# A change to a kernel

A Trainium2 kernel in Tile. Each change is traced through the code before it is run; then its result is given, and at the end why.

## The inputs

From the reference program:

~~~python
D_MODEL = 1024
BATCH = 1
SEQ = 2048
DEPTH = 2
DEC_BATCH = 8
DEC_SEQ = 4
PAST_LEN = 4096
PAGE_SIZE = 128
N_MIXERS = 2
N_ATTN_LAYERS = (DEPTH + N_MIXERS - 1) // N_MIXERS
N_RWKV_LAYERS = DEPTH // N_MIXERS
N_META = 16
RMS_EPS = 1e-6
A_HEADS = 16
A_KV_HEADS = 4
A_GROUP = A_HEADS // A_KV_HEADS
A_HEAD_DIM = 64
A_WIDTH = A_HEADS * A_HEAD_DIM
A_KV_WIDTH = A_KV_HEADS * A_HEAD_DIM
WINDOW = 128
BLOCK = 128
N_BUCKETS = 32
MAX_DISTANCE = 128
R_HEAD_DIM = 64
R_HEADS = D_MODEL // R_HEAD_DIM
R_WIDTH = R_HEADS * R_HEAD_DIM
DECAY_LORA = 64
ICLR_LORA = 64
GN_EPS = 64e-5
N_SHIFT_MIX = 6
kernel_name = "hybrid_swa_sink_rwkv7_step"
_drawn_inputs = setup_inputs
def setup_inputs(seed: int = 0) -> dict:
    key = jax.random.key(seed)
    ks = jax.random.split(key, 32)
    nrm = jax.random.normal
    f32 = jnp.float32
    NA, NR = N_ATTN_LAYERS, N_RWKV_LAYERS
    return {
        "x_prompt": nrm(ks[0], (BATCH, SEQ, D_MODEL), f32),
        "x_sample": nrm(ks[1], (DEC_BATCH, DEC_SEQ, D_MODEL), f32),
        "cache_win_k": nrm(ks[2], (NA, DEC_BATCH, min(WINDOW, PAST_LEN), A_KV_HEADS, A_HEAD_DIM), f32),
        "cache_win_v": nrm(ks[3], (NA, DEC_BATCH, min(WINDOW, PAST_LEN), A_KV_HEADS, A_HEAD_DIM), f32),
        "state_wkv": 0.3 * nrm(ks[4], (NR, DEC_BATCH, R_HEADS, R_HEAD_DIM, R_HEAD_DIM), f32),
        "state_shift": nrm(ks[5], (NR, DEC_BATCH, D_MODEL), f32),
        "meta_tokens": nrm(ks[6], (N_META, D_MODEL), f32),
        "rel_bias_table": 0.5 * nrm(ks[7], (N_BUCKETS, A_HEADS), f32),
        "norm_gain": 1.0 + 0.05 * nrm(ks[8], (DEPTH, D_MODEL), f32),
        "final_gain": 1.0 + 0.05 * nrm(ks[9], (D_MODEL,), f32),
        "attn_w_in": nrm(ks[10], (NA, D_MODEL, 2 * A_WIDTH + 2 * A_KV_WIDTH), f32) * D_MODEL ** -0.5,
        "attn_sinks": 0.5 * nrm(ks[11], (NA, A_HEADS), f32),
        "attn_w_out": nrm(ks[12], (NA, A_WIDTH, D_MODEL), f32) * A_WIDTH ** -0.5,
        "rwkv_mu": jax.random.uniform(ks[13], (NR, N_SHIFT_MIX, D_MODEL), f32),
        "rwkv_w_in": nrm(ks[14], (NR, 4, D_MODEL, R_WIDTH), f32) * D_MODEL ** -0.5,
        "rwkv_w0": -1.0 + 0.5 * nrm(ks[15], (NR, R_WIDTH), f32),
        "rwkv_w1": nrm(ks[16], (NR, D_MODEL, DECAY_LORA), f32) * D_MODEL ** -0.5,
        "rwkv_w2": 0.5 * nrm(ks[17], (NR, DECAY_LORA, R_WIDTH), f32) * DECAY_LORA ** -0.5,
        "rwkv_a0": 0.5 * nrm(ks[18], (NR, R_WIDTH), f32),
        "rwkv_a1": nrm(ks[19], (NR, D_MODEL, ICLR_LORA), f32) * D_MODEL ** -0.5,
        "rwkv_a2": 0.5 * nrm(ks[20], (NR, ICLR_LORA, R_WIDTH), f32) * ICLR_LORA ** -0.5,
        "rwkv_k_k": 0.85 + 0.05 * nrm(ks[21], (NR, R_WIDTH), f32),
        "rwkv_k_a": 1.0 + 0.05 * nrm(ks[22], (NR, R_WIDTH), f32),
        "rwkv_r_k": 0.1 * nrm(ks[23], (NR, R_HEADS, R_HEAD_DIM), f32),
        "rwkv_ln_gamma": 1.0 + 0.05 * nrm(ks[24], (NR, R_WIDTH), f32),
        "rwkv_ln_beta": 0.02 * nrm(ks[25], (NR, R_WIDTH), f32),
        "rwkv_w_out": nrm(ks[26], (NR, R_WIDTH, D_MODEL), f32) * R_WIDTH ** -0.5,
    }
def setup_inputs(seed=0):
    import zlib
    import numpy as np
    out = dict(_drawn_inputs(seed))
    spreads = {}
    factors = {'attn_sinks': 8.0, 'rwkv_k_k': 4.482, 'rwkv_ln_gamma': 2.707, 'rwkv_ln_beta': 6.633}
    for name, (base, spread) in spreads.items():
        noise = np.random.default_rng([zlib.crc32(name.encode()), seed]).standard_normal(out[name].shape)
        drawn = base * np.exp(spread * noise) if base else spread * noise
        out[name] = __import__('jax').numpy.asarray(drawn.astype(out[name].dtype))
    for name, factor in factors.items():
        out[name] = (out[name] * factor).astype(out[name].dtype)
    return out
~~~

## The kernel

This version passes the check below. Parts that the changes do not touch are left out, as marked.

~~~python
import math
from contextlib import ExitStack
import numpy as np
import concourse.bass as bass
import concourse.tile as tile
from concourse import mybir
from concourse._compat import with_exitstack
F32 = mybir.dt.float32
F16 = mybir.dt.float16
I32 = mybir.dt.int32
AF = mybir.ActivationFunctionType
ALU = mybir.AluOpType
AX = mybir.AxisListType
PSUM = bass.MemoryType.PSUM
DRAM = bass.MemoryType.DRAM
P = 128
D = 1024
KC = 8
# ... lines 19 to 24 left out
def tile_hybrid_step(ctx: ExitStack, tc: tile.TileContext, a, o, c):
    nc = tc.nc
    v_, s_, g_, t_ = nc.vector, nc.scalar, nc.gpsimd, nc.tensor
# ... lines 28 to 31 left out
    def act(out, in_, func=AF.Identity, **kw):
        s_.activation(out=out, in_=in_, func=func, **kw)
    def tt(e, out, in0, in1, op):
        e.tensor_tensor(out=out, in0=in0, in1=in1, op=op)
    def stt(out, in0, scalar, in1, op0, op1):
        v_.scalar_tensor_tensor(out=out, in0=in0, scalar=scalar, in1=in1, op0=op0, op1=op1)
    def dma(out, in_):
        nc.sync.dma_start(out=out, in_=in_)
    cst = ctx.enter_context(tc.tile_pool(name="cst", bufs=1))
    dram = ctx.enter_context(tc.tile_pool(name="dram", bufs=1, space=DRAM))
    dramr = ctx.enter_context(tc.tile_pool(name="dramr", bufs=3, space=DRAM))
# ... lines 43 to 72 left out
        g_.tensor_scalar(out=ms[:n], in0=ssq[:n], scalar1=1.0 / D, scalar2=1e-6, op0=ALU.mult, op1=ALU.add)
# ... lines 74 to 101 left out
    with ExitStack() as ph:
        wp = ph.enter_context(tc.tile_pool(name="w0", bufs=1))
        cs = ph.enter_context(tc.tile_pool(name="c0", bufs=1))
        wk = ph.enter_context(tc.tile_pool(name="wk0", bufs=1))
        pd = ph.enter_context(tc.tile_pool(name="pd0", bufs=2, space=PSUM))
        pa = ph.enter_context(tc.tile_pool(name="pa0", bufs=1, space=PSUM))
# ... lines 108 to 131 left out
                    ps = pd.tile([P, 4, n], F32, name="pd", tag="pd")
# ... lines 133 to 152 left out
        fps = pd.tile([P, 512], F32, name="pd", tag="pd")
# ... lines 154 to 165 left out
            bps = pd.tile([P, 4, P], F32, name="pd", tag="pd")
# ... lines 167 to 170 left out
        v_.tensor_scalar(out=sinks, in0=sinks, scalar1=8.0, scalar2=None, op0=ALU.mult)
# ... lines 172 to 179 left out
        def project(b, x):
# ... lines 181 to 185 left out
            ps = pd.tile([P, 2, nb], F32, name="pd", tag="pd")
# ... lines 187 to 191 left out
            for t in blocks[b]:
                n, off = ntok(t), place[t][1]
                vt = wk.tile([P, 256], F32, name="vt", tag="vt", bufs=6)
                ps = pd.tile([P, 512], F32, name="pd", tag="pd")
# ... lines 196 to 204 left out
                ps = pd.tile([P, len(gs), nb], F32, name="pd", tag="pd")
# ... lines 206 to 214 left out
                ps = pd.tile([P, len(gs), nb], F32, name="pd", tag="pd")
# ... lines 216 to 223 left out
        def softmax(s, rows, nh, w, sk):
# ... lines 225 to 229 left out
            es = wk.tile([P, 16], F32, name="es", bufs=3)
# ... lines 231 to 243 left out
        def attend(t, kpair, koff, kprev, poff, vt, vprev, qp, gT, off):
            for gi in range(2):
                oT = pa.tile([P, 4, P], F32, name="oT", tag="oT", bufs=1)
                for half in range(2):
                    kv, hs = gi * 2 + half, slice(half * 64, half * 64 + 64)
                    sc = pa.tile([P, 4, P], F32, name="sc", tag="sc", bufs=2)
# ... lines 250 to 277 left out
        def meta_attend(y0):
            om = pa.tile([P, 8, 32], F32, name="oT", tag="oT", bufs=1)
            for kv in range(4):
                hs, gi = slice((kv % 2) * 64, (kv % 2) * 64 + 64), kv // 2
                ps = pa.tile([P, 4, P], F32, name="sc", tag="sc", bufs=2)
# ... lines 283 to 297 left out
        def sample_attend(y0):
# ... lines 299 to 324 left out
            ktm = pa.tile([P, 4, P], F32, name="sc", tag="sc", bufs=2)
# ... lines 326 to 332 left out
            for b in range(NB):
# ... lines 334 to 340 left out
                ps = pa.tile([P, 512], F32, name="sc", tag="sc", bufs=2)
                v_.memset(ps[:, :160], 0.0)
                for kv in range(4):
                    hs, gi = slice((kv % 2) * 64, (kv % 2) * 64 + 64), kv // 2
# ... lines 345 to 350 left out
            for b in range(NB):
# ... lines 352 to 359 left out
                for kv in range(4):
                    hs, gi = slice((kv % 2) * 64, (kv % 2) * 64 + 64), kv // 2
# ... lines 362 to 400 left out
        ktm = pa.tile([P, 4, P], F32, name="sc", tag="sc", bufs=2)
# ... lines 402 to 404 left out
        v_.tensor_copy(out=kt_o.rearrange("p (i c) -> p i c", i=2), in_=ktm[:, 0:2, :])
# ... lines 406 to 408 left out
    with ExitStack() as ph:
        wp = ph.enter_context(tc.tile_pool(name="w1", bufs=1, reuse_waits="tile"))
        cs = ph.enter_context(tc.tile_pool(name="c1", bufs=1, reuse_waits="tile"))
        wk = ph.enter_context(tc.tile_pool(name="wk1", bufs=1, reuse_waits="tile"))
        big = ph.enter_context(tc.tile_pool(name="big1", bufs=4, reuse_waits="tile"))
        pd = ph.enter_context(tc.tile_pool(name="pd1", bufs=5, space=PSUM, reuse_waits="tile"))
        pm = ph.enter_context(tc.tile_pool(name="pm1", bufs=2, space=PSUM, reuse_waits="tile"))
        pl = ph.enter_context(tc.tile_pool(name="pl1", bufs=1, space=PSUM, reuse_waits="tile"))
        rw = [a["rwkv_w_in"][0, i].rearrange("(kc p) e -> p kc e", p=P) for i in range(4)]
        def out_rows(kp, ch):
            cols = slice(ch * 512, ch * 512 + 512)
            res = []
            for u in range(2):
                i = 2 * kp + u
                h = 8 * (i // 4) + (i % 4)
                for half in range(2):
                    hh = h + 4 * half
# ... lines 426 to 437 left out
        def stage1(b):
# ... lines 439 to 442 left out
            for t in blocks[b]:
# ... lines 444 to 454 left out
                    ps = pd.tile([P, 512], F32, name="pd", tag="pd")
# ... lines 456 to 463 left out
                for hf in range(2):
# ... lines 465 to 468 left out
                    hs = slice(hf * 4, hf * 4 + 4)
# ... lines 470 to 483 left out
        def delta(b, xn):
# ... lines 485 to 487 left out
            if b > 0:
                tt(g_, dx, xn[:, :, 0:nb], xc, ALU.subtract)
            else:
# ... lines 491 to 495 left out
                g_.memset(dx[:, :, 0:1], 0.0)
# ... lines 497 to 519 left out
        def mix_pair(m, xn, dx, nb):
            parts = []
            for q2 in range(2):
                pr_ = wk.tile([P, 2, 2, 2, nb], F16, name="xpr", tag="xpr", bufs=3)
# ... lines 524 to 534 left out
        for b in range(nblk):
# ... lines 536 to 548 left out
            lsp = wk.tile([P, 2, nb], F16, name="lsp", tag="lsp", bufs=1)
# ... lines 550 to 557 left out
            for m, wts, dst in ((0, w_r, r_d), (1, w_kk, k_d)):
                prs = mix_pair(m, xn, dx, nb)
                xsel = lambda kc, part: prs[kc // 4][:, (kc // 2) % 2, part, kc % 2, :]
                for i0 in range(0, 8, G):
                    gs = list(range(i0, min(i0 + G, 8)))
                    ps = pd.tile([P, len(gs), nb], F32, name="pd", tag="pd")
# ... lines 564 to 573 left out
            for t in blocks[b]:
                n, off = ntok(t), place[t][1]
                res = big.tile([P, 2, 8, 64], F32, name="resv", tag="big")
                for ch in range(2):
                    ps = pd.tile([P, 512], F32, name="pd", tag="pd")
                    dense_xs(ps[:n], lambda kc, part: w_vv[ch * 4 + kc // 2][:, kc % 2, part, :],
                             lambda kc, part: prs[kc // 4][:, (kc // 2) % 2, part, kc % 2, off:off + n])
                    act(res[:n, :, 4 * ch:4 * ch + 4, :], ps[:n].rearrange("p (g e d) -> p e g d", e=2, d=64), scale=1.0 / WSC)
                dma(v_d[t].rearrange("n e x -> n (e x)"), res[:n].rearrange("p e g d -> p (e g d)"))
    with ExitStack() as ph:
# ... lines 584 to 593 stand in the diff
            return x
        w2h = cs.tile([P, 2, D], F16, name="w2h")
        w2l = cs.tile([66, 2, D], F16, name="w2l")
        bst = wk.tile([1, 2, D], F32, name="bst", tag="L", bufs=nbuf["L"])
        for q, (wn, bn) in enumerate((("rwkv_w2", "rwkv_w0"), ("rwkv_a2", "rwkv_a0"))):
            st = wk.tile([P, D], F32, name="w2st", tag="L", bufs=nbuf["L"])
# ... lines 600 to 606 left out
        bsp = wk.tile([1, 2, 2, D], F16, name="bsp", tag="L", bufs=nbuf["L"])
# ... lines 608 to 612 left out
        v_.tensor_scalar(out=k_k, in0=k_k, scalar1=-1.0, scalar2=None, op0=ALU.mult)
        k_a = vec("k_a", "rwkv_k_a")
        k_b = cs.tile([P, KC, 1], F32, name="k_b")
        v_.tensor_scalar(out=k_b, in0=k_a, scalar1=-0.5, scalar2=1.0, op0=ALU.mult, op1=ALU.add)
        k_h = cs.tile([P, KC, 1], F32, name="k_h")
        v_.tensor_scalar(out=k_h, in0=k_a, scalar1=0.5, scalar2=None, op0=ALU.mult)
        rk = cs.tile([P, KC, 1], F32, name="rk")
        dma(rk[:, :, 0], a["rwkv_r_k"][0].rearrange("(g e) d -> (e d) g", e=2))
        sel = cs.tile([P, KC, 32], F32, name="sel")
        dma(sel, c["headsel"])
        rsel = cs.tile([P, KC, 32], F32, name="rsel")
        tt(v_, rsel, sel, rk.broadcast_to([P, KC, 32]), ALU.mult)
        fold = cs.tile([P, 16], F32, name="fold")
        dma(fold, c["fold"])
        smk = cs.tile([P, 64], F32, name="smk")
# ... lines 628 to 633 stand in the diff
        dma(rst, c["reset"])
        rst0 = cs.tile([P, 4 * 32], F16, name="rst0")
        dma(rst0, c["reset0"])
        l2s = []
        for i in range(2):
            l2 = cs.tile([66, 2, P], F16, name=f"l2_{i}")
            g_.memset(l2[64:66], 1.0)
            l2s.append(l2)
        lng = cs.tile([P, 2, 8, 64], F32, name="lng")
        lnb = cs.tile([P, 2, 8, 64], F32, name="lnb")
        rwg = a["rwkv_w_in"][0, 3].rearrange("(kc p) e -> p kc e", p=P)
        w_g = []
        def late_consts():
            for dst, key in ((lng, "rwkv_ln_gamma"), (lnb, "rwkv_ln_beta")):
                gv = a[key].rearrange("o (g e d) -> o e g d", e=2, d=64)
                for e in range(2):
                    dma(dst[:, e], gv[:, e].broadcast_to([P, 8, 64]))
            for ch in range(2):
                for kp in range(4):
                    w_g.append(load_block(cs, wk, "L", [(whole, rwg[:, 2 * kp:2 * kp + 2, ch * 512:(ch + 1) * 512])],
                                          [2, 512], f"wgg{ch}{kp}", bufs=nbuf["L"]))
        HS = [(0, slice(0, 64)), (1, slice(64, 128))]
        OS = [slice(64, 128), slice(0, 64)]
        LSs = []
        for i in range(4):
            ls = cs.tile([P, 2, KC, 64], F32, name=f"LS_{i}")
# ... lines 660 to 665 stand in the diff
        def begin(idx, t, off, n, kind):
            u = Unit()
            u.idx, u.t, u.off, u.n, u.kind = idx, t, off, n, kind
            u.nch = n // 32
            u.np = (u.nch + 1) // 2
            u.cols = slice(off, off + n)
            u.hn, u.hb, u.Z, u.LS = [], [], [], [None, None]
            return u
        def head_sums(u, selt, x, hs):
            hp = pz.tile([P, 512], F32, name="pz", tag="pz")
            for i in range(4):
                mm(hp[32 * i:32 * i + 32, :u.n], selt[:, hs.start + i, :], x[:, i, :], True, True)
            hq = wk.tile([P, P], F32, name="hq", tag="hq", bufs=4)
            act(hq[:, :u.n], hp[:, :u.n])
            return hq
        def decay(u, half):
            n, nch, t = u.n, u.nch, u.t
# ... lines 683 to 689 stand in the diff
            u.r = r = wk.tile([P, 4, n], F32, name="r", tag="r", bufs=1)
            dma(r, r_d[t][:, hs, u.cols])
            u.k = k = wk.tile([P, 4, n], F32, name="k", tag="k", bufs=nbuf["k"])
            dma(k, k_d[t][:, hs, u.cols])
            W = 33 if u.kind != "s" else 32
            lw = wk.tile([P, 4, nch, W], F32, name="lw", tag="lw", bufs=1)
            u.aa = aa = wk.tile([P, 4, n], F32, name="aa", tag="aa", bufs=1)
            if u.kind != "s":
                g_.memset(lw[:, :, :, 0], 0.0)
            Pt = lw[:, :, :, W - 32:W]
            for q in range(2):
                ps = pz.tile([P, 4, n], F32, name="pz", tag="pz")
                for j in range(4):
                    gc = slice((half * 4 + j) * P, (half * 4 + j + 1) * P)
                    mm(ps[:, j, :], w2h[:, q, gc], u.l1[:, q, :], True, False)
# ... lines 705 to 708 left out
            mask = rst0 if u.kind == "s" else rst[:, :4 * nch * 33]
# ... lines 710 to 713 left out
            if u.kind == "s":
# ... lines 715 to 720 left out
                v_.tensor_copy(out=u.pe[:, hs], in_=lw[:, :, 0, 3:32:4])
            else:
                Pp = lw[:, :, :, 0:32]
                v_.tensor_copy(out=u.pe[:, hs, :nch], in_=Pt[:, :, :, 31])
            kk = wk.tile([P, 4, n], F32, name="kk", tag="kk", bufs=1)
            tt(v_, kk, k, k_k[:, hs].broadcast_to([P, 4, n]), ALU.mult)
            sq = wk.tile([P, 4, n], F32, name="sq", tag="tmp", bufs=2)
            act(sq, kk, AF.Square)
            u.hn.append(head_sums(u, sel, sq, hs))
            BK = wk.tile([P, 4, 4, 64], F32, name="BK", tag="BK", bufs=nbuf["BK"])
            u.BK.append(BK)
            tmp = wk.tile([P, 4, n], F32, name="tmp", tag="tmp", bufs=2)
            stt(tmp, aa, 1.0, ip, ALU.add, ALU.mult)
            stt(BK[:, :, :nch, 0:32], c32(kk), -0.5, c32(tmp), ALU.mult, ALU.mult)
            for j in range(4):
                gr = half * 4 + j
                act(aa[:, j, :], aa[:, j, :], scale=k_h[:, gr, :], bias=k_b[:, gr, :])
            for c2 in range(u.np):
                w = min(2, nch - 2 * c2)
                cr = slice(2 * c2, 2 * c2 + w)
                for e, es in HS:
                    av = u.L[c2][es, e, :w, hs, :].rearrange("p c g x -> p g c x")
                    tt(v_, av[:, :, :, 0:32], c32(kk)[es, :, cr], Pp[es, :, cr], ALU.mult)
                    tt(v_, av[:, :, :, 32:64], c32(r)[es, :, cr], Pt[es, :, cr], ALU.mult)
        def scores(u, half):
            n, nch = u.n, u.nch
            hs = slice(half * 4, half * 4 + 4)
            kh, BK = u.k, u.BK[half]
            tt(v_, kh, u.aa, kh, ALU.mult)
            tt(v_, BK[:, :, :nch, 32:64], c32(kh), c32(u.ip), ALU.mult)
# ... lines 751 to 761 stand in the diff
            if u.kind != "m":
                rkh = wk.tile([P, 4, n], F32, name="rkh", tag="tmp", bufs=2)
                tt(v_, rkh, u.r, kh, ALU.mult)
                u.hb.append(head_sums(u, rsel, rkh, hs))
        def norms(u):
            n, nch = u.n, u.nch
# ... lines 768 to 780 stand in the diff
                    mm(bps[:n, :16], u.hb[i][:, :n], fold, i == 0, i == 1)
                u.bont = wk.tile([P, 16], F32, name="bont", tag="bont", bufs=3)
# ... lines 783 to 811 stand in the diff
            XT = wk.tile([P, 16, 32], F32, name="XT", tag="XT", bufs=1)
            for j in range(31):
                cc, w = j // 2 + 1, 31 - j
                tt(g_, XT[:, :cc, :w], LA[:, j:j + 1, j + 1:].broadcast_to([P, cc, w]),
                   X[:, :cc, j:j + 1].broadcast_to([P, cc, w]), ALU.mult)
                tt(g_, X[:, :cc, j + 1:], X[:, :cc, j + 1:], XT[:, :cc, :w], ALU.add)
# ... lines 818 to 836 stand in the diff
                scores(u, half)
                if half == 0:
                    yield
# ... lines 840 to 853 stand in the diff
            w = min(2, u.nch - 2 * c2)
            u.LS[c2] = [LSs[(LScount[0] + cc) % 4] for cc in range(w)]
# ... lines 856 to 862 stand in the diff
                for cc in range(w):
                    for e in range(2):
                        act(u.LS[c2][cc][OS[e], e, hs, :], ps[cc * 64:cc * 64 + 64, :, e, :])
        def solve(u, ch, Z, RU, R0s):
            for i in range(4):
                for gh in range(2):
                    for e in range(2):
                        q = slice(quad(e, gh), quad(e, gh) + 32)
                        mm(RU[q, 1, i, :], u.TT[q, ch, i, :], R0s[q, i, :], True, True)
            for gh in range(2):
                for e in range(2):
                    b0, q0 = OS[e].start, quad(e, gh)
                    act(Z[b0:b0 + 32, e, gh * 4:gh * 4 + 4, :], RU[q0:q0 + 32, 1])
        def chain(u, ch):
            Z, L, LS = u.Z[ch], u.L[ch // 2][:, :, ch % 2], u.LS[ch // 2][ch % 2]
            RU = pr.tile([P, 2, 4, 64], F32, name="RU", tag="RU", bufs=1)
            for i in range(4):
                for gh in range(2):
                    for e in range(2):
                        gr, q0 = gh * 4 + i, quad(e, gh)
                        mm(RU[q0:q0 + 32, 0, i, :], L[:, e, gr, 0:32], Z[:, e, gr, :], True, True)
            if ch + 1 < u.nch:
                Zn = new_Z(u, ch + 1)
                u.Z.append(Zn)
            elif u.next is not None:
                Zn = new_Z(u.next, 0)
# ... lines 889 to 895 stand in the diff
            for gr in range(KC):
                for e, es in HS:
                    mm(Sp[es, gr, :], LS[:, e, gr, :], Z[:, e, gr, :], True, True)
            if Zn is None:
                u.S = wk.tile([P, KC, 64], F32, name="S", tag="tmp", bufs=2)
                tt(v_, u.S, Sp, u.pe[:, :, ch:ch + 1].broadcast_to([P, KC, 64]), ALU.mult)
            else:
# ... lines 903 to 909 stand in the diff
                        mm(u.Y[e][32 * ch:32 * ch + 32, gr, :], u.L[ch // 2][:, e, ch % 2, gr, 32:64],
                           u.Z[ch][:, e, gr, :], True, True)
        def sample_chain(u):
            sw = a["state_wkv"][0].rearrange("(bp b2) (g e) v k -> b2 v g bp e k", b2=2, e=2)
# ... lines 914 to 920 stand in the diff
                    for e in range(2):
                        dma(sl[b2 * 64:b2 * 64 + 64, :, e], sw[b2, :, gr, :, e])
                ps = pz.tile([P, 4, P], F32, name="pz", tag="pz")
                for bp in range(4):
                    t_.transpose(out=ps[:, bp, :], in_=sl[:, bp].rearrange("p e k -> p (e k)"), identity=ident)
                ST = wk.tile([P, NB, 64], F32, name="ST", tag="gt", bufs=nbuf["gt"])
                act(ST.rearrange("p b v -> p (b v)"), ps.rearrange("p a b -> p (a b)"))
                return ST
            for gr in range(KC):
# ... lines 930 to 932 left out
                for e, es in HS:
                    for b in range(NB):
                        av = Am[es, b].rearrange("p (x t) -> p x t", x=2)[:, :, 4 * b:4 * b + 4]
                        v_.tensor_copy(out=av, in_=L[es, e, gr].rearrange("p (x t) -> p x t", x=2)[:, :, 4 * b:4 * b + 4])
                ps = pz.tile([P, 512], F32, name="pz", tag="pz")
                for b in range(NB):
                    for e, es in HS:
                        mm(ps[es, 0:64], Am[es, b, :], ST[es, b, :], b == 0, b == NB - 1)
                for e, es in HS:
                    q0 = quad(e, gr // 4)
                    act(R0s[q0:q0 + 32, gr % 4, :], ps[e * 64:e * 64 + 32, 0:64])
# ... lines 944 to 946 left out
            RU = pr.tile([P, 2, 4, 64], F32, name="RU", tag="RU", bufs=1)
            for gr in range(KC):
                for e in range(2):
                    q0 = quad(e, gr // 4)
                    mm(RU[q0:q0 + 32, 0, gr % 4, :], L[OS[e], e, gr, 0:32], Z[OS[e], e, gr, :], True, True)
            tt(v_, R0s, R0s, RU[:, 0], ALU.add)
            solve(u, 0, Z, RU, R0s)
            u.Y = []
            for e in range(2):
                ps = pz.tile([P, KC, 64], F32, name="pz", tag="pz")
                for gr in range(KC):
                    mm(ps[0:32, gr, :], L[OS[e], e, gr, 32:64], Z[OS[e], e, gr, :], True, True)
                tt(v_, ysum[:, e], ysum[:, e], ps[0:32], ALU.add)
                u.Y.append(ysum[:, e])
            yield
            u.done = True
            for gr in range(KC):
                ST = old_state(gr)
                um = wk.tile([P, NB, 64], F32, name="um", tag="tmp", bufs=2)
                for e in range(2):
                    tt(v_, um[OS[e]], Z[OS[e], e, gr, None, :].broadcast_to([64, NB, 64]),
                       bmk[OS[e]].unsqueeze(2).broadcast_to([64, NB, 64]), ALU.mult)
                Sp = pz.tile([P, NB, 64], F32, name="pz", tag="pz")
                for e, es in HS:
                    mm(Sp[es].rearrange("p b v -> p (b v)"), LS[OS[e], e, gr, :],
                       um[OS[e]].rearrange("p b v -> p (b v)"), True, True)
                tt(v_, ST, ST, Sp, ALU.add)
                tt(v_, ST, ST, u.pe[:, gr, :].unsqueeze(2).broadcast_to([P, NB, 64]), ALU.mult)
                ps = pz.tile([P, 4, P], F32, name="pz", tag="pz")
# ... lines 976 to 984 left out
        def group_norm(u):
            n = u.n
            u.ytm = wk.tile([P, 2, 8, 64], F32, name="ytm", tag="ytm", bufs=1)
# ... lines 988 to 990 left out
            bc = lambda x: x[:n].unsqueeze(2).broadcast_to([n, 16, 64])
            for e in range(2):
                v_.tensor_reduce(out=mean[:n, e * 8:e * 8 + 8], in_=u.Y[e][:n], axis=AX.X, op=ALU.add)
            v_.tensor_scalar(out=mean[:n], in0=mean[:n], scalar1=1.0 / 64, scalar2=None, op0=ALU.mult)
            for e in range(2):
                tt(v_, u.ytm[:n, e], u.Y[e][:n], mean[:n, e * 8:e * 8 + 8].unsqueeze(2).broadcast_to([n, 8, 64]), ALU.subtract)
            for e in range(2):
                ysq = wk.tile([P, 8, 64], F32, name="ysq", tag="ysq", bufs=1)
                act(ysq[:n], u.ytm[:n, e], AF.Square)
                v_.tensor_reduce(out=var[:n, e * 8:e * 8 + 8], in_=ysq[:n], axis=AX.X, op=ALU.add)
            g_.tensor_scalar(out=var[:n], in0=var[:n], scalar1=1.0 / 64, scalar2=64e-5, op0=ALU.mult, op1=ALU.add)
            tt(g_, var[:n], var[:n], mhalf[:n], ALU.pow)
            tt(v_, y, y, bc(var), ALU.mult)
        def bonus(u):
            n = u.n
            yf = u.ytm[:n]
            tt(v_, yf, yf, lng[:n], ALU.mult)
            tt(v_, yf, yf, lnb[:n], ALU.add)
# ... lines 1009 to 1015 stand in the diff
            if ch == 0:
                bi, off = place[u.t]
                u.xg = wk.tile([P, KC // 2, 2, 2, n], F16, name="xg", tag="xg", bufs=1)
# ... lines 1019 to 1025 stand in the diff
            act(gt[:n], ps[:n], AF.Tanh, scale=0.5 / WSC)
# ... lines 1027 to 1033 stand in the diff
            act(yp[:, 0], yps, scale=1.0 / WSC)
            stt(yp[:, 1], yps, 1.0 / WSC, yp[:, 0], ALU.mult, ALU.subtract)
            dma(y1_d[u.t][:, :, hs], yp)
        def finish(u):
# ... lines 1038 to 1045 left out
        units = [(0, 0, 32, "m")] + [(t, 0, P, "p") for t in range(1, NT + 1)]
        us = [begin(i, *x) for i, x in enumerate(units)]
        for i, u in enumerate(us):
            u.next = us[i + 1] if i + 1 < len(us) else None
# ... lines 1050 to 1059 stand in the diff
        for i in range(len(us) + 1):
            work = []
            if i + 2 < len(us):
                work.append(elementwise(us[i + 2]))
            if i >= 2:
                work.append(finish(us[i - 1]))
            u = us[i] if i < len(us) else None
            for ch in range(4):
                if u is not None and ch < u.nch:
                    chain(u, ch)
                if u is not None and ch == 0 and u.np == 2:
# ... lines 1071 to 1080 stand in the diff
            ps = pz.tile([P, 4, P], F32, name="pz", tag="pz")
            for j in range(4):
                t_.transpose(out=ps[:64, j, :], in_=S[:, hf * 4 + j, :], identity=ident)
            act(so[:, hf * 4:hf * 4 + 4].rearrange("p g e k -> p g (e k)"), ps[:64])
        dma(o["new_wkv_p"][0, 0].rearrange("h v k -> v h k"), so.rearrange("v g e k -> v (g e) k"))
        rec.close()
        wp = ph.enter_context(tc.tile_pool(name="w3", bufs=1, reuse_waits="tile"))
# ... lines 1088 to 1094 stand in the diff
        w_o = [load_block(wp, wk, "h1", [(whole, rwo[:, 2 * kp:2 * kp + 2, ch * 512:(ch + 1) * 512])], [2, 512],
                          f"woo{ch}{kp}", bufs=3) for ch in range(2) for kp in range(4)]
        fg = wk.tile([P, D], F32, name="fg")
        dma(fg, a["final_gain"].rearrange("(o d) -> o d", o=1).broadcast_to([P, D]))
        sample = begin(0, 0, 32, 32, "s")
        def sample_all():
            for _ in elementwise(sample):
# ... lines 1102 to 1107 stand in the diff
            yield
            for _ in sample_chain(sample):
                yield
            for _ in finish(sample):
                yield
        def project_out(t):
            n = P if t else 32
            yp = wk.tile([P, 2, KC, n], F16, name="yo", tag="yo", bufs=3)
# ... lines 1116 to 1118 left out
            for ch in range(2):
                sl = slice(ch * 512, (ch + 1) * 512)
                ps = pd.tile([P, 512], F32, name="pd", tag="pd")
# ... lines 1122 to 1132 left out
        for t in range(1, NT + 1):
            for _ in range(2):
                next(background, None)
# ... lines 1136 to 1143 left out
def _consts():
    f = np.float32
    q = np.arange(P)[:, None]
    j = np.arange(P)[None, :]
    out = {"ident": np.eye(P, dtype=f), "flip": np.ascontiguousarray(np.eye(P, dtype=f)[::-1])}
    rel = (127 - np.arange(256)) % 128
    nf = np.maximum(rel, 16).astype(f)
    large = 16 + (np.log(nf / f(16)) / f(math.log(128 / 16)) * f(16)).astype(np.int32)
    bucket = np.where(rel < 16, rel, np.minimum(large, 31))
    out["onehot"] = (np.arange(32)[:, None] == bucket[None, :]).astype(f)
    out["upmask"] = (j > q).astype(np.int32)
    out["cmaskT"] = (q <= j).astype(f)
    out["m1mask"] = np.where((j <= q) | (j >= 112), 0.0, NEG).astype(f)
    q2, j2 = np.arange(32)[:, None], np.arange(32)[None, :]
    out["metamask"] = np.where((j2 <= q2) & (j2 >= 16), 0.0, NEG).astype(f)
    row_t = (np.arange(P) % 16) % 4
    out["smask_c"] = np.where(np.arange(P)[None, :] > row_t[:, None], 0.0, NEG).astype(f)
    n = np.arange(32)
    b = np.arange(NB)
    ok = (n[None, None, :] // 4 == b[None, :, None]) & (n[None, None, :] % 4 <= row_t[:, None, None])
    out["smask_n"] = np.where(ok, 0.0, NEG).astype(f)
    jj = np.arange(P) % 32
    t32 = np.arange(32)
# ... lines 1167 to 1169 left out
    out["wmask"] = np.concatenate([ma, mr], 1)
    out["wmask_s"] = np.concatenate([ma * same, mr * same], 1)
    out["bmask"] = (jj[:, None] // 4 == b[None, :]).astype(f)
    hh = np.arange(P)[:, None, None] // 64
    out["laneid"] = (np.arange(32)[None, None, :] == 2 * np.arange(16)[None, :, None] + hh).astype(f)
    rs = np.ones((P, KC * 4, 33), f)
    rs[:, :, 0] = 0
    out["reset"] = rs.reshape(P, -1)[:, :4 * 4 * 33].astype(np.float16)
    r0 = np.ones((P, 4, 32), np.float16)
    r0[:, :, ::4] = 0
# ... lines 1180 to 1187 stand in the diff
def _outs(seq):
    return [("y_prompt", (1, seq, D)), ("y_sample", (8, 4, D)), ("new_k_p", (1, 1, 128, 4, 64)),
            ("new_v_p", (1, 1, 128, 4, 64)), ("new_wkv_p", (1, 1, 16, 64, 64)), ("new_shift_p", (1, 1, D)),
            ("new_k_s", (1, 8, 128, 4, 64)), ("new_v_s", (1, 8, 128, 4, 64)), ("new_wkv_s", (1, 8, 16, 64, 64)),
            ("new_shift_s", (1, 8, D))]
def build(inputs):
# ... lines 1194 to 1196 left out
    for name in _INS:
        x = np.ascontiguousarray(inputs[name])
        arrays["in_" + name] = x
        a[name] = nc.dram_tensor("in_" + name, x.shape, mybir.dt.from_np(x.dtype), kind="ExternalInput").ap()
    for name, x in _consts().items():
        x = np.ascontiguousarray(x)
        arrays["c_" + name] = x
        c[name] = nc.dram_tensor("c_" + name, x.shape, mybir.dt.from_np(x.dtype), kind="ExternalInput").ap()
    outs = _outs(inputs["x_prompt"].shape[1])
    for name, shape in outs:
        o[name] = nc.dram_tensor("out_" + name, shape, F32, kind="ExternalOutput").ap()
# ... lines 1208 to 1215 left out
~~~

## The check

Each version is built for the chip and then run in the instruction-level simulator with its race detector on. The run must end, and the outputs must be finite and agree with the reference within bounds. A version can fail by a data race, a semaphore race, a deadlock, NaN or inf, wrong values, a read of memory that it has not written, or a refusal by the build. The simulator fills memory that was never written with NaN and refuses most reads of bytes that still belong to an earlier tile. Tile gives a tile its slot at its first write; tiles of one tag take their slots in the order in which the code first writes them, while other ready work may be reordered; a deadlock over slots is found when the kernel is built. The race detector takes semaphore waits and drains, with what follows from them, as order. Queue order serves between TensorE's matmuls and transposes, except in the row-tile case below; on another engine it does not order a compute instruction's write after an earlier compute instruction's read, whatever the distance. It also counts as data races, when nothing orders them, two engines on one PSUM bank and 32-partition quadrant, reads included; two matmuls from different row tiles of one tiling mode into one bank and quadrant; and two Pool instructions in which different Q7 cores both read or both write the same 16 partitions, the cores being counted from each operand's start partition. A wait on an engine's compute instruction covers its earlier compute instructions. Most reads of SBUF or PSUM bytes last written under another tensor's name are refused, padding included.

## Change 1, to the kernel above

~~~diff
--- before.py
+++ after.py
@@ -584,10 +584,11 @@
         cs = ph.enter_context(tc.tile_pool(name="c2", bufs=1, reuse_waits="tile"))
         rec = ph.enter_context(ExitStack())
         wk = rec.enter_context(tc.tile_pool(name="wk2", bufs=1, reuse_waits="tile"))
-        pz = rec.enter_context(tc.tile_pool(name="pz", bufs=2, space=PSUM, reuse_waits="tile"))
-        psc = rec.enter_context(tc.tile_pool(name="psc", bufs=1, space=PSUM, reuse_waits="tile"))
+        pz = rec.enter_context(tc.tile_pool(name="pz", bufs=3, space=PSUM, reuse_waits="tile"))
+        pk = rec.enter_context(tc.tile_pool(name="pk", bufs=1, space=PSUM, reuse_waits="tile"))
+        pf = rec.enter_context(tc.tile_pool(name="pf", bufs=2, space=PSUM, reuse_waits="tile"))
         pr = rec.enter_context(tc.tile_pool(name="pr", bufs=1, space=PSUM, reuse_waits="tile"))
-        nbuf = {"L": 6, "BK": 4, "Z": 5, "gt": 2, "k": 2}
+        nbuf = {"L": 6, "BK": 4, "Z": 5, "gt": 1, "k": 2}
         def vec(name, key):
             x = cs.tile([P, KC, 1], F32, name=name)
             dma(x[:, :, 0], a[key][0].rearrange("(kc p) -> p kc", p=P))
@@ -628,6 +629,11 @@
         dma(smk, c["wmask"])
         smk_s = cs.tile([P, 64], F32, name="smk_s")
         dma(smk_s, c["wmask_s"])
+        smk_a = cs.tile([P, 32], F32, name="smk_a")
+        v_.tensor_copy(out=smk_a, in_=smk_s[:, 0:32])
+        for i in range(2):
+            g_.memset(smk[64 * i:64 * i + 32, 0:32], 0.0)
+            g_.memset(smk_s[64 * i:64 * i + 32, 0:32], 0.0)
         bmk = cs.tile([P, NB], F32, name="bmk")
         dma(bmk, c["bmask"])
         rst = cs.tile([P, 4 * 4 * 33], F16, name="rst")
@@ -660,6 +666,10 @@
             for e, es in HS:
                 v_.tensor_copy(out=ls[es, e], in_=ident[es, None, es].broadcast_to([64, KC, 64]))
             LSs.append(ls)
+        Zs = [wk.tile([P, 2, KC, 64], F32, name=f"Z_{i}") for i in range(nbuf["Z"])]
+        for e in range(2):
+            for i in range(nbuf["Z"]):
+                (g_ if e else v_).memset(Zs[i][OS[e].start:OS[e].start + 32, e], 0.0)
         c32 = lambda x: x.rearrange("p g (c j) -> p g c j", j=32)
         class Unit:
             pass
@@ -683,7 +693,7 @@
             hs = slice(half * 4, half * 4 + 4)
             if half == 0:
                 u.pe = wk.tile([P, KC, 8], F32, name="pe", tag="pe", bufs=4)
-                u.l1 = wk.tile([P, 2, n], F16, name="l1", tag="l1", bufs=2)
+                u.l1 = wk.tile([P, 2, n], F16, name="l1", tag="l1", bufs=1)
                 dma(u.l1, lo_d[t][:, :, u.cols])
                 u.l2 = l2s[u.idx % 2]
                 dma(u.l2[0:64, :, :n], lo_d[t][0:64, :, u.cols])
@@ -751,11 +761,18 @@
             mk = smk_s if u.kind == "s" else smk
             for c2 in range(u.np):
                 w = min(2, nch - 2 * c2)
-                ps = psc.tile([P, 2, 4, 64], F32, name="sc", tag="sc", bufs=1)
+                ps = pz.tile([P, 2, 4, 64], F32, name="pz", tag="pz")
                 for cc in range(w):
                     for j in range(4):
                         for e, es in HS:
                             mm(ps[OS[e], cc, j, :], BK[es, j, 2 * c2 + cc, :], u.L[c2][es, e, cc, half * 4 + j, :], True, True)
+                for e, es in HS:
+                    b0 = OS[e].start
+                    la = u.LAs[32 * (1 - e):32 * (1 - e) + 32, half, 2 * c2:2 * c2 + w]
+                    if u.kind == "s":
+                        tt(v_, la, ps[b0:b0 + 32, :w, :, 0:32], smk_a[b0:b0 + 32, None, None, :].broadcast_to([32, w, 4, 32]), ALU.mult)
+                    else:
+                        act(la, ps[b0:b0 + 32, :w, :, 0:32])
                 for e, es in HS:
                     tt(v_, u.L[c2][OS[e], e, :w, hs, :], ps[OS[e], :w],
                        mk[OS[e], None, None, :].broadcast_to([64, w, 4, 64]), ALU.mult)
@@ -768,13 +785,12 @@
             nps = pz.tile([P, 512], F32, name="pz", tag="pz")
             for i in range(2):
                 mm(nps[:16, :n], fold, u.hn[i][:, :n], i == 0, i == 1)
-            nsq = wk.tile([16, P], F32, name="nsq", tag="nsq", bufs=2)
+            nsq = wk.tile([16, P], F32, name="nsq", tag="nsq", bufs=1)
             v_.tensor_scalar(out=nsq[:, :n], in0=nps[:16, :n], scalar1=1e-24, scalar2=None, op0=ALU.max)
             v_.reciprocal(out=nsq[:, :n], in_=nsq[:, :n])
-            u.ln_d = ln_d = dramr.tile([2, 4, 8, 32], F32, name="ln_d", tag="ln_d")
-            for e in range(2):
-                dma(ln_d[e, :nch].rearrange("c g i -> g c i"),
-                    nsq[e * 8:e * 8 + 8, :n].rearrange("g (c i) -> g c i", i=32))
+            u.ln_d = dramr.tile([4, nch, 4, 32], F32, name="ln_d", tag=f"ln_d{nch}")
+            for q in range(4):
+                dma(u.ln_d[q].rearrange("c g i -> g c i"), nsq[4 * q:4 * q + 4, :n].rearrange("g (c i) -> g c i", i=32))
             if u.kind != "m":
                 bps = pz.tile([P, 512], F32, name="pz", tag="pz")
                 for i in range(2):
@@ -783,29 +799,20 @@
                 v_.tensor_copy(out=u.bont[:n], in_=bps[:n, :16])
         def inverse(u):
             nch = u.nch
-            nl = nch * 8
-            la_d = dramr.tile([2, 32, 32, 32], F32, name="la_d", tag="la_d")
-            tt_d = dramr.tile([2, 32, 32, 32], F32, name="tt_d", tag="tt_d")
-            for c2 in range(u.np):
-                w = min(2, nch - 2 * c2)
-                for e in range(2):
-                    b0 = OS[e].start
-                    dma(la_d[e, c2 * 16:c2 * 16 + 8 * w].rearrange("l j i -> j l i"),
-                        u.L[c2][b0:b0 + 32, e, :w, :, 0:32].rearrange("p c g i -> p (c g) i"))
+            nl = nch * 16
+            la_d = dramr.tile([2, nl // 2, 32, 32], F32, name="la_d", tag=f"la_d{nch}")
+            tt_d = dramr.tile([32, 4, 4 * nch * 32], F32, name="tt_d", tag=f"tt_d{nch}")
+            for e in range(2):
+                dma(la_d[e].rearrange("l j i -> j l i"),
+                    u.LAs[32 * e:32 * e + 32].rearrange("p h c g i -> p (h c g) i"))
             LA = wk.tile([P, 32, 32], F32, name="LA", tag="LA", bufs=1)
             ln = wk.tile([P, 32], F32, name="ln", tag="ln", bufs=2)
             if nch < 4:
                 g_.memset(LA, 0.0)
                 g_.memset(ln, 1.0)
-                for hh in range(2):
-                    for e in range(2):
-                        l0 = hh * 64 + e * 32
-                        dma(LA[l0:l0 + nl], la_d[e, :nl])
-                        dma(ln[l0:l0 + nl], u.ln_d[e, :nch].rearrange("c g i -> (c g) i"))
-            else:
-                for hh in range(2):
-                    dma(LA[hh * 64:hh * 64 + 64], la_d.rearrange("e l j i -> (e l) j i"))
-                    dma(ln[hh * 64:hh * 64 + 64], u.ln_d.rearrange("e c g i -> (e c g) i"))
+            for hh in range(2):
+                dma(LA[hh * 64:hh * 64 + nl], la_d.rearrange("e l j i -> (e l) j i"))
+                dma(ln[hh * 64:hh * 64 + nl], u.ln_d.rearrange("q c g i -> (q c g) i"))
             tt(g_, LA, LA, ln.unsqueeze(2).broadcast_to([P, 32, 32]), ALU.mult)
             X = wk.tile([P, 16, 32], F32, name="X", tag="X", bufs=1)
             dma(X, c["laneid"])
@@ -818,19 +825,14 @@
             tt(g_, X, X, ln[:, None, :].broadcast_to([P, 16, 32]), ALU.mult)
             u.TT = TT = wk.tile([P, 4, 4, 32], F32, name="TT", tag="TT", bufs=2)
             for hh in range(2):
-                for e in range(2):
-                    l0 = hh * 64 + e * 32
-                    dma(tt_d[e, hh:32:2, :nl].rearrange("k l i -> l k i"), X[l0:l0 + nl])
-            for e in range(2):
-                for gh in range(2):
-                    q0 = quad(e, gh)
-                    dma(TT[q0:q0 + 32, :nch].rearrange("k c g i -> k c (g i)"),
-                        tt_d[e, :, :nl].rearrange("k (c g) i -> k c (g i)", g=KC)[:, :, gh * 128:gh * 128 + 128])
+                dma(tt_d[hh:32:2].rearrange("k q (l i) -> (q l) k i", i=32), X[hh * 64:hh * 64 + nl])
+            dma(TT[:, :nch].rearrange("p c g i -> p (c g i)"), tt_d.rearrange("k q x -> q k x"))
         def quad(e, gh):
             return 32 * (gh + 2 * (1 - e))
         def elementwise(u):
             u.L = [wk.tile([P, 2, 2, KC, 64], F32, name="L", tag="L", bufs=nbuf["L"]) for _ in range(u.np)]
             u.BK = []
+            u.LAs = wk.tile([64, 2, u.nch, 4, 32], F32, name="LAs", tag="LAs", bufs=1)
             for half in range(2):
                 decay(u, half)
                 yield
@@ -840,14 +842,15 @@
             norms(u)
             inverse(u)
             yield
+        Zcount = [0]
         def new_Z(u, ch):
-            Z = wk.tile([P, 2, KC, 64], F32, name="Z", tag="Z", bufs=nbuf["Z"])
+            Z = Zs[Zcount[0] % nbuf["Z"]]
+            Zcount[0] += 1
             for e in range(2):
                 load_v(u, ch, e, Z)
             return Z
         def load_v(u, ch, e, Z):
             b0, r0 = OS[e].start, u.off + ch * 32
-            g_.memset(Z[b0:b0 + 32, e], 0.0)
             dma(Z[b0 + 32:b0 + 64, e].rearrange("p g d -> p (g d)"), v_d[u.t][r0:r0 + 32, e, :])
         LScount = [0]
         def keys(u, c2):
@@ -856,7 +859,7 @@
             LScount[0] += 2
             for half in range(2):
                 hs = slice(half * 4, half * 4 + 4)
-                ps = pz.tile([P, 4, 2, 64], F32, name="pz", tag="pz")
+                ps = pk.tile([P, 4, 2, 64], F32, name="kt", tag="kt", bufs=1)
                 for j in range(4):
                     t_.transpose(out=ps[:w * 64, j].rearrange("p e d -> p (e d)"),
                                  in_=u.BK[half][:, j, 2 * c2:2 * c2 + w, :].rearrange("p c x -> p (c x)"), identity=ident)
@@ -889,7 +892,7 @@
                 u.next.Z.append(Zn)
             else:
                 Zn = None
-            R0s = wk.tile([P, 4, 64], F32, name="R0s", tag="R0s", bufs=2)
+            R0s = wk.tile([P, 4, 64], F32, name="R0s", tag="R0s", bufs=1)
             act(R0s, RU[:, 0])
             solve(u, ch, Z, RU, R0s)
             Sp = pr.tile([P, KC, 64], F32, name="Sp", tag="Sp", bufs=1)
@@ -903,7 +906,7 @@
                 for e, es in HS:
                     tt(v_, Zn[es, e], Sp[es], u.pe[es, :, ch:ch + 1].broadcast_to([64, KC, 64]), ALU.mult)
         def outputs(u):
-            u.Y = [pr.tile([P, KC, 64], F32, name=f"Y{e}", tag=f"Y{e}", bufs=1) for e in range(2)]
+            u.Y = [pf.tile([P, KC, 64], F32, name=f"Y{e}", tag="pf") for e in range(2)]
             for gr in range(KC):
                 for e in range(2):
                     for ch in range(u.nch):
@@ -914,7 +917,7 @@
             so = o["new_wkv_s"][0].rearrange("(bp b2) (g e) v k -> b2 v g bp e k", b2=2, e=2)
             Z, L, LS = u.Z[0], u.L[0][:, :, 0], u.LS[0][0]
             ysum = wk.tile([32, 2, KC, 64], F32, name="ysum", tag="ysum", bufs=1)
-            R0s = wk.tile([P, 4, 64], F32, name="R0s", tag="R0s", bufs=2)
+            R0s = wk.tile([P, 4, 64], F32, name="R0s", tag="R0s", bufs=1)
             def old_state(gr):
                 sl = wk.tile([P, 4, 2, 64], F32, name="sl", tag="sl", bufs=2)
                 for b2 in range(2):
@@ -1009,7 +1012,7 @@
             for e in range(2):
                 vt = wk.tile([P, 8, 64], F32, name="vt", tag="ysq", bufs=1)
                 dma(vt[:n].rearrange("p g d -> p (g d)"), v_d[u.t][u.cols, e, :])
-                tt(v_, vt[:n], vt[:n], u.bont[:n, e * 8:e * 8 + 8].unsqueeze(2).broadcast_to([n, 8, 64]), ALU.mult)
+                tt(v_, vt[:n], vt[:n], u.bont[:n, 8 - e * 8:16 - e * 8].unsqueeze(2).broadcast_to([n, 8, 64]), ALU.mult)
                 tt(v_, u.ytm[:n, e], u.ytm[:n, e], vt[:n], ALU.add)
         def gate(u, ch):
             n = u.n
@@ -1019,7 +1022,7 @@
                 dma(u.xg.rearrange("p q h u n -> p (q h u) n"),
                     xg_d[bi].rearrange("p q h u n -> p (q h u) n")[:, :, off + u.off:off + u.off + n])
             hs = slice(4 * ch, 4 * ch + 4)
-            ps = pr.tile([P, 512], F32, name="pd", tag="pd", bufs=1)
+            ps = pf.tile([P, 512], F32, name="pd", tag="pf")
             dense_xs(ps[:n], lambda kc, part: w_g[ch * 4 + kc // 2][:, kc % 2, part, :],
                      lambda kc, part: u.xg[:, kc // 2, part, kc % 2, :])
             gt = wk.tile([P, 512], F32, name="gt", tag="gt", bufs=nbuf["gt"])
@@ -1027,7 +1030,7 @@
             stt(gt[:n], gt[:n], 1.0, ps[:n], ALU.add, ALU.mult)
             g4 = gt[:n].rearrange("p (g e d) -> p g e d", e=2, d=64)
             tt(v_, g4, g4, u.ytm[:n, :, hs, :].rearrange("p e g d -> p g e d"), ALU.mult)
-            yps = pz.tile([P, 4, n], F32, name="pz", tag="pz")
+            yps = pf.tile([P, 4, n], F32, name="yps", tag="pf")
             for j in range(4):
                 t_.transpose(out=yps[:, j, :], in_=gt[:n, j * P:(j + 1) * P], identity=ident[:n, :n])
             yp = wk.tile([P, 2, 4, n], F16, name="yp", tag="yp", bufs=1)
@@ -1050,10 +1053,9 @@
         for u in us[:2]:
             for _ in elementwise(u):
                 pass
-        Z0 = wk.tile([P, 2, KC, 64], F32, name="Z", tag="Z", bufs=nbuf["Z"])
+        Z0 = new_Z(us[0], 0)
         for e, es in HS:
             g_.memset(Z0[es, e], 0.0)
-            load_v(us[0], 0, e, Z0)
         us[0].Z.append(Z0)
         keys(us[0], 0)
         late_consts()
@@ -1071,10 +1073,10 @@
                     keys(u, 1)
                 if i + 1 < len(us) and ch == 2:
                     keys(us[i + 1], 0)
+                for w in work:
+                    next(w, None)
                 if u is not None and ch == 3 and u.kind == "p":
                     outputs(u)
-                for w in work:
-                    next(w, None)
         S = us[-1].S
         so = wk.tile([64, KC, 2, 64], F32, name="so", tag="L", bufs=nbuf["L"])
         for hf in range(2):
@@ -1088,7 +1090,8 @@
         wk = ph.enter_context(tc.tile_pool(name="wk3", bufs=1, reuse_waits="tile"))
         pd = ph.enter_context(tc.tile_pool(name="pd3", bufs=3, space=PSUM, reuse_waits="tile"))
         pz = ph.enter_context(tc.tile_pool(name="pz3", bufs=2, space=PSUM, reuse_waits="tile"))
-        psc = ph.enter_context(tc.tile_pool(name="psc3", bufs=1, space=PSUM, reuse_waits="tile"))
+        pk = pz
+        pf = ph.enter_context(tc.tile_pool(name="pf3", bufs=1, space=PSUM, reuse_waits="tile"))
         pr = ph.enter_context(tc.tile_pool(name="pr3", bufs=1, space=PSUM, reuse_waits="tile"))
         nbuf = {"L": 1, "BK": 2, "Z": 1, "gt": 2, "k": 1}
         rwo = a["rwkv_w_out"][0].rearrange("(kc p) e -> p kc e", p=P)
@@ -1102,6 +1105,7 @@
                 yield
             Z = wk.tile([P, 2, KC, 64], F32, name="Z", tag="Z", bufs=nbuf["Z"])
             for e in range(2):
+                g_.memset(Z[OS[e].start:OS[e].start + 32, e], 0.0)
                 load_v(sample, 0, e, Z)
             sample.Z.append(Z)
             keys(sample, 0)
@@ -1180,8 +1184,8 @@
     out["reset0"] = r0.reshape(P, -1)
     hs = np.zeros((P, KC, 32), f)
     for g in range(KC):
-        hs[:64, g, g] = 1
-        hs[64:, g, 8 + g] = 1
+        hs[:64, g, 8 + g] = 1
+        hs[64:, g, g] = 1
     out["headsel"] = hs
     out["fold"] = (np.arange(P)[:, None] % 32 == np.arange(16)[None, :]).astype(f)
     return out
~~~

### Trace

1. The hunks in order.
 - Pools: `pz` 2 to 3 banks, `psc` dropped, new `pk` (1) and `pf` (2); `nbuf["gt"]` 2 to 1.
 - Masks: new `smk_a`, copied from `smk_s`; columns 0:32 of `smk` and `smk_s` zeroed on partitions 0-31 and 64-95.
 - `Zs`: five fixed tiles, U rows zeroed once. `l1`, `nsq` and `R0s` go to one buffer.
 - `scores`: tile from `pz`; a second reader fills `LAs`.
 - `norms`/`inverse`: lanes reordered as (q, c, g); DRAM tags carry nch.
 - `new_Z` rotates; `load_v` loses its memset. `keys` uses `pk`; `outputs` and `gate` use `pf`.
 - `bont` slice and `headsel` swapped; `outputs` moved behind `work`; phase 3 pools rebound.

2. PSUM banks. Phase 2: pz 3, pk 1, pf 2, pr `RU` 1 and `Sp` 1, which is 8. Phase 3: `pk = pz` adds tag "kt" with bufs=1 to pz3, so pd3 3, pz3 2+1, pf3 1, pr3 `RU` 1 = 8; `chain`, which has pr's `Sp`, is not called there. Eight banks exist. The closures look up `pk` and `pf` at the call, so the rebinding reaches them.

3. SBUF. Added per partition: `LAs` 2·4·4·32·4 = 4096 and `smk_a` 128. Freed: `gt` 2048, `l1` 512, `R0s` 1024, `nsq` 512 = 4096. Net growth is 128 bytes in `cs`; the total cannot be formed from the printed lines. In phase 3 `LAs` costs 1024, while `R0s` alone gives back 1024.

4. Does `pf` deadlock on slots? `Y0` and `Y1` hold both slots after `outputs(u_i)`. In trip i+1 `finish(u_i)` runs; `group_norm` reads both Y, and `gate` needs the resulting `ytm`. The body of `finish` is left out, but gate cannot give its result before group_norm. `ps` is last read by `stt(gt[:n], gt[:n], 1.0, ps[:n], ...)`, then `yps` is written, then read by `yp`. The fourth `next` of trip i+1 comes before `outputs(u_{i+1})` now, so those Y tiles come after the gates in tag order. With one buffer in phase 3, `yps` needs `ps` released, and its readers precede the transposes. No cycle.

5. The single buffers. `l1` belongs to one unit's `decay` halves, and `us[i+2]`'s elementwise finishes within trip i. `R0s` is written by `act`, read by `solve`, then rewritten by the next chain. `gt` is used up before the next gate; `nsq` ends at its DMAs. Each old reader precedes the next first write in code order.

6. Z ring. Are stale U rows harmful? `RU` multiplies `L[:, e, gr, 0:32]` by all 128 rows of Z. Rows b0..b0+31 (64-95 for e=0, 0-31 for e=1) hold an older U now. The L rows there are score × `mk`, and the memset made `mk` zero in columns 0:32 on exactly those partitions. Finite × 0 adds nothing. On the first use `Zs[i][OS[e].start:OS[e].start + 32, e]` was zeroed; the V rows come from the DMA, the state rows from `Zn` or `Z0`'s memset. No NaN fill is read. Columns 32:64 still read the U rows, after `solve` has written them.

7. Z rotation. Unit 0 takes slot 0; unit 1 slots 1,2,3,4; unit 2's first is count 5, slot 0, long dead. A middle unit starting at count a uses a..a+3, its successor a+4; count a+5, which reuses slot a, arrives in the next trip's `chain(u, 0)`, written after `outputs`. These are ordinary tiles, so the write-after-read on `outputs`' matmuls is tracked. The Pool memsets of `Z0` state rows and of U rows for e=1 hit different bytes (index e differs).

8. Mask. `LAs` for p and m is unmasked. Is that wrong? `inverse` takes only `LA[:, j:j+1, j+1:]`, columns past j, so the triangle is implicit. The definition of `ma` is left out; the signs (`k_k` times -1, the -0.5 in BK, `ALU.add` in the recurrence) fit a plain 0/1 mask. For "s" the batch mask is kept through `smk_a`, which is copied before the Pool memset of `smk_s`; Tile orders that pair.

9. `LAs` operands. For e=0, b0=64 and the destination is partitions 32-63; for e=1, 0 to 0-31. Shapes are [32, w, 4, 32] on both sides; w = 2,2 for nch 4 and 1 for nch 1. The ACT and the DVE read one score bank: the Trainium skill's PSUM page says even two reads from different engines collide. Tile serializes a same-bank pair of engines within a tensor. The `tensor_tensor` has one PSUM input and one SBUF input, so the two-PSUM limit and the two-SBUF quadrant hazard do not arise.

10. Lane order. `headsel` now puts e=1 at columns 0-7 and e=0 at 8-15. `nsq[4*q:4*q+4]`: q=0,1 are e=1 with gh 0,1; q=2,3 are e=0. `quad(e, gh)/32` = gh + 2(1-e) gives the same q. `LAs` block 0 is e=1, then h, c, g: lane = (q, c, g). `ln` flattens (q c g) alike. nl = 64 for nch 4, 16 for nch 1, where LA and ln are filled first. `rsel` derives from `sel`, so bont's e=0 heads are at 8:16, matching `8 - e * 8:16 - e * 8`.

11. `tt_d` is [32, 4, 128·nch]. Both hh writes fill k = hh, hh+2, ..., all q and all l; (q l) merges since the q stride is 4·nch·32. The read gives `TT` partition q·32+k, free (c g i); `solve` reads `u.TT[q, ch, i, :]`, the same place. Full coverage: no unwritten DRAM is read. The nch tags keep shapes apart, and the accesses to these DRAM tiles are under Tile's tracking.

12. One open operand: `dma(TT[:, :nch].rearrange("p c g i -> p (c g i)"), tt_d.rearrange("k q x -> q k x"))` has a [128, x] destination against a [4, 32, x] source. Element counts and row-major order agree: 128·512 each at nch 4. The Trainium skill does not say whether shapes must match dim by dim. The descriptors move runs of x, equal on both sides, and the destination's partitions are dim 0 alone, as required. No printed line refuses it.

13. Phase 3 sample: `g_.memset` zeroes the U rows before `load_v`, so the old content is restored. `sample_chain` uses `L[OS[e], e, gr, 0:32]` with zero U rows and zero L rows; the product is that of V alone, as intended.

14. Weighing. No certain fault emerged. The riskiest new accesses are the stale U rows in Z, closed by the zeroed `smk` columns and the one-time memsets, and the unequal DMA ranks of step 12, where a build refusal is the remaining possibility. The forecast is that the version builds, runs to the end and agrees with the reference.

Verdict before the run: it passes the check (chance of passing: 77 in 100).

### Result

The version passed the check.

## Why change 1 passed

A near version deadlocked:

~~~text
DeadlockException: Deadlock detected!
Tile xg_20569 (needed by I-20570, InstDMACopy from kernel.py::39) is waiting for a slot of tag 'xg' (without tag= or offset=, a tile's tag is its name) of pool 'wk2' (bufs=1); all of that tag's slots are held by xg_19784.
Tile ytm_20291 (needed by I-20297, InstTensorTensor from kernel.py::35) is waiting for a slot of tag 'ytm' (without tag= or offset=, a tile's tag is its name) of pool 'wk2' (bufs=1); all of that tag's slots are held by ytm_19506.
Tile pd_20108 (needed by I-20109, InstMatmult from kernel.py::31) is waiting for a slot of tag 'pf' of pool 'pf' (bufs=2); all of that tag's slots are held by Y0_19884, Y1_19885.
[cut]
~~~

From that version to this one (the hunks that bear on the fault; 8 others are left out):

~~~diff
--- before.py
+++ after.py
@@ -1079,8 +1074,8 @@
                 if i + 1 < len(us) and ch == 2:
                     keys(us[i + 1], 0)
+                for w in work:
+                    next(w, None)
                 if u is not None and ch == 3 and u.kind == "p":
                     outputs(u)
-                for w in work:
-                    next(w, None)
         S = us[-1].S
         so = wk.tile([64, KC, 2, 64], F32, name="so", tag="L", bufs=nbuf["L"])
~~~

The easiest place to break was the two-slot tag "pf". It now serves `Y0`, `Y1`, and in `gate` both `pd` and `yps`. `outputs(u)` fills both slots, and they come free only when `group_norm` of that unit, in the next trip, has read both Y tiles into `ytm`.

The near version had `outputs(u)` before `for w in work: next(w, None)`. At `ch == 3` the new unit's Y tiles therefore came ahead of work still left in the previous unit's `finish`. Its message shows the cycle. `pd_20108` waits for "pf", held by `Y0_19884` and `Y1_19885`. `ytm_20291` waits for `ytm_19506`. Likely the latter is the previous unit's `ytm`, which the waiting `gate` has still to read, while the new `ytm` is what `group_norm` needs to release the Y tiles. `xg` is stuck alike.

The passing version moves the `next` loop above `outputs(u)`, so `pd` and `yps` of the older unit are written first in tag order. The deciding rule, from the stated check: tiles of one tag are first written in code order, and a slot cycle is found at build. No other edit between the two versions is printed; that the 8 left-out hunks play no part rests on their being left out as not bearing on the fault. The body of `finish` is left out, so its split over the four `next` calls is inferred.

The trace in hindsight. The forecast was right. Step 4 decided it: "the fourth `next` of trip i+1 comes before `outputs(u_{i+1})` now". It did not name the `ytm` link that the near message shows.

Recounted: the banks of step 2, the bytes of step 3, the Z slots of step 7 and the lane counts of steps 10 and 11 all agree with the code. The reason in step 7, "index e differs", covers only the e=0 state rows of `Z0`; its e=1 state rows share the index with the Pool-cleared U rows and differ from them in partitions, 64-127 against 0-31.

Step 4 leaned on the left-out `finish`, step 8 on the left-out definition of `ma`. The result settles the doubt of step 12: the build accepts the DMA with unequal ranks. It also settles that the SBUF total fits and that the mask reading gives right values in the test. Nothing about the chip follows from the simulator pass.

To carry over. When PSUM tiles of a pipelined loop are merged into one tag, list their first writes in code order across neighbouring units, and check that no tile held into the next trip is written before older work that still needs a slot of that tag.
